# A change to a kernel

A Trainium2 kernel in raw Bass. Each change is traced through the code before it is run; then its result is given, and at the end why.

## The inputs

From the reference program:

~~~python
D_MODEL = 2048
BATCH = 1
SEQ = 256
DEPTH = 1
DEC_BATCH = 8
DEC_SEQ = 1
PAST_LEN = 1024
PAGE_SIZE = 128
EPS = 1e-6
NEG_INF = -1e30
F32 = jnp.float32
POOL_WINDOWS = (2, 4, 8, 16)
POOL_GROUP = D_MODEL // 8
POOL_WIDTH = POOL_GROUP * len(POOL_WINDOWS)
POOL_HIST = max(POOL_WINDOWS) - 1
DIL_CONFIGS = ((128, 1), (512, 4), (2048, 16))
N_DIL = len(DIL_CONFIGS)
DIL_HEAD_DIM = 128
DIL_HEADS = D_MODEL // 256
DIL_WIDTH = DIL_HEADS * DIL_HEAD_DIM
DIL_BLOCK = 128
GLA_HEADS = 4
GLA_KEY_WIDTH = D_MODEL // 2
GLA_VAL_WIDTH = D_MODEL
GLA_DK = GLA_KEY_WIDTH // GLA_HEADS
GLA_DV = GLA_VAL_WIDTH // GLA_HEADS
GLA_RANK = 16
GLA_TAU = 16.0
GLA_CHUNK = 64
N_BRANCH = 3
COL_SIZES = (POOL_WIDTH,) + (DIL_WIDTH,) * (3 * N_DIL) + (GLA_KEY_WIDTH, GLA_KEY_WIDTH, GLA_VAL_WIDTH, GLA_VAL_WIDTH, GLA_RANK, N_BRANCH * D_MODEL)
N_IN = sum(COL_SIZES)
REL_BUCKETS = 32
REL_MAX_DIST = 2048
N_REL_HEADS = N_DIL * DIL_HEADS
MEM_LEN = 256
X_HEADS = 4
D_FF = 11 * D_MODEL // 4
~~~

The reference program's inputs, by name, type and shape:

~~~text
x_prompt: float32 [1, 256, 2048]
x_sample: float32 [8, 1, 2048]
state_pool: float32 [1, 8, 15, 1024]
cache_dil1_kv: float32 [1, 8, 128, 2, 8, 128]
cache_dil2_kv: float32 [1, 8, 512, 2, 8, 128]
cache_dil3_kv: float32 [1, 8, 1024, 2, 8, 128]
state_gla: float32 [1, 8, 4, 256, 512]
cache_mem_kv: float32 [1, 8, 256, 2, 4, 256]
state_ffn_conv: float32 [1, 8, 2, 11264]
mem_prompt: float32 [1, 256, 2048]
rel_bias: float32 [32, 24]
norm_mix_pre: float32 [1, 2048]
norm_mix_post: float32 [1, 2048]
w_in: float32 [1, 2048, 22544]
pool_w: float32 [1, 4, 256, 256]
pool_scale: float32 [1, 1024]
gla_w_a2: float32 [1, 16, 1024]
gla_b_a: float32 [1, 1024]
gla_norm: float32 [1, 2048]
w_br_pool: float32 [1, 1024, 2048]
w_br_dil: float32 [1, 1024, 2048]
w_br_gla: float32 [1, 2048, 2048]
w_mix_out: float32 [1, 2048, 2048]
norm_x_pre: float32 [1, 2048]
norm_x_post: float32 [1, 2048]
norm_mem: float32 [1, 2048]
w_xq: float32 [1, 2048, 1024]
w_xkv: float32 [1, 2048, 2048]
w_xo: float32 [1, 1024, 2048]
norm_ffn_pre: float32 [1, 2048]
norm_ffn_post: float32 [1, 2048]
w_up: float32 [1, 2048, 11264]
conv_w: float32 [1, 3, 11264]
conv_b: float32 [1, 11264]
w_down: float32 [1, 5632, 2048]
~~~

## The kernel

This version passes the check below. Parts that the changes do not touch are left out, as marked.

~~~python
from contextlib import ExitStack
import numpy as np
import concourse.bass as bass
from concourse import mybir
from concourse.alu_op_type import AluOpType as ALU
F32 = mybir.dt.float32
F32R = mybir.dt.float32r
ACT = mybir.ActivationFunctionType
AX = mybir.AxisListType
ds = bass.ds
P = 128
D = 2048
# ... lines 13 to 51 left out
    def at(self, name, body=0):
        return self.sem, body * self.n + (self.n + self.names.index(name) + 1)
# ... lines 54 to 73 left out
    def before(self, b, i=0):
        return self.evac[b], i * self.outs.count(b) + (self.base[b] + 1)
def build(nc, A):
    with ExitStack() as ctx:
# ... lines 78 to 85 left out
        def at(name, shape, off, dt=F32):
            return nc.alloc_sbuf_tensor_at(name, shape, dtype=dt, offset=off, align_bytes=8)
        TB = T * 4
        W_RAW, W_HI, W_LO = (region(RING * SLOT * 4) for _ in range(3))
        R_HH, R_HL = (region(KB * TB) for _ in range(2))
        R_YH, R_YL = (region(FH * TB) for _ in range(2))
        R_M = region(KB * TB)
        R_X = region(KB * TB)
        R_CONST = region(512 * 2 + 2048)
# ... lines 95 to 105 left out
        ident = at("identity", [P, P], R_CONST)
# ... lines 107 to 223 left out
        bank = [ctx.enter_context(nc.psum_tensor(f"bank{b}", [P, 512], F32)) for b in range(8)]
# ... lines 225 to 282 left out
        G_SET = steps("gpsimd_setup", "ident0 ident ones neg stat keep1 keep apart rows0")
# ... lines 284 to 295 left out
        A_GT = steps("scalar_gla_tail", " ".join(f"sd{b}_{t}" for b in range(NS) for t in range(2))
                     + " om0 om1 om2 om3 os sq root yh0 yh1 yh2 yh3")
        V_GT = steps("vector_gla_tail", "qm " + " ".join(f"sn{b}_{t}" for b in range(NS) for t in range(2))
# ... lines 299 to 311 left out
        V_PO = steps("vector_pool", "pos cinv " + " ".join(
            (f"l{g - 1} ua{g - 1} ub{g - 1} " if g else "") + " ".join(f"w{g}_{k}" for k in range(g + 1))
# ... lines 314 to 364 left out
        def x_names(names):
            return " ".join(f"{n}_{h}" for slot in X_SLOTS for w, h in slot for n in names.get(w, "").split())
# ... lines 367 to 374 left out
        xc_in = [[sem(f"mem_cache_{n}_{half}_loaded") for half in ("first", "second")] for n in "abc"]
# ... lines 376 to 383 left out
        V_H = steps("vector_conv_history", "h0 h1 h2 h3")
# ... lines 385 to 393 left out
        P_Y = steps("tensor_y", "c0 c1 c2 c3 c4 " + " ".join(f"y{c}" for c in range(4)))
        A_Y = steps("scalar_y", " ".join(f"y{c} z{c}" for c in range(4)))
        V_Y = steps("vector_y", "c0 c1 c2 c3 c4 " + " ".join(f"y{c}" for c in range(4)))
# ... lines 397 to 468 left out
        def turn(out, in_, rows):
            return nc.tensor.transpose(out, in_, ident[0:rows, 0:rows])
# ... lines 471 to 490 left out
        def _(sp):
# ... lines 492 to 619 left out
            for c in range(4):
                sp.wait_ge(*V_Y.at(f"y{c}"))
# ... lines 622 to 628 left out
        def _(pool):
            for s, n in credits:
                pool.sem_inc(s, n)
            nc.gpsimd.memset(ident[:, :], 0.0).then_inc(G_SET("ident0"), 1)
            pool.wait_ge(*G_SET.at("ident0"))
            nc.gpsimd.affine_select(out=ident[:, :], in_=ident[:, :], compare_op=ALU.not_equal, fill=1.0, base=0,
                                    pattern=[[-1, P]], channel_multiplier=1).then_inc(G_SET("ident"), 1)
# ... lines 636 to 771 left out
            for kind, h, user in (("v", 2, 1), ("k", 3, 2)):
                for half in range(2):
                    pool.wait_ge(*V_X.at(f"k{4 * half + 3}_{user}"))
# ... lines 775 to 787 left out
            pool.wait_ge(*V_Y.at("c4"))
# ... lines 789 to 793 left out
        def _(act):
# ... lines 795 to 907 left out
            def gla_tail(k, h):
                if k < 5:
                    for b in TAIL_SEQS[k]:
                        act.wait_ge(ss_in[b // 2 % 3], state_count(b // 2, h))
                        for t in range(2):
                            st = pair_state(b)[:, t, :]
                            nc.scalar.activation(st, st, ACT.Copy, scale=la[:, ds(h * 2 + t, 1), NP + b])\
                                .then_inc(A_GT(f"sd{b}_{t}"), 1)
# ... lines 916 to 1171 left out
            def x_piece(w, h):
# ... lines 1173 to 1175 left out
                if w == "sc":
# ... lines 1177 to 1179 left out
                    for m in range(2):
                        nc.scalar.activation(xp[:, m, :], bank[XP_BANKS[h]][:, m * NP:(m + 1) * NP], ACT.Exp, scale=1.0 / 16,
                                             bias=xst[:, 2 + m:3 + m], accum_out=xst[:, 4 + m:5 + m])\
                            .then_inc(A_X(f"e{m}_{h}"), 1)
# ... lines 1184 to 1202 left out
                if w == "po":
# ... lines 1204 to 1206 left out
                    for c in range(4):
                        rows = slice(32 * c, 32 * c + NS)
                        copy(xom[rows, :], bank[3][rows, 0:NP]).then_inc(A_X(f"om{c}_{h}"), 1)
# ... lines 1210 to 1255 left out
                        .then_inc(A_N[1](f"hi{t}"), 1)
                if c:
                    squares(c - 1)
            squares(7)
            act.wait_ge(*V_N[1].at("var2"))
            nc.scalar.activation(rstd[:, :], rstd[:, :], ACT.Sqrt).then_inc(A_N[1]("root2"), 1)
            for half, (up, up_e, down, down_e) in enumerate(PH_FFN):
                def conv(p, S, V, j, i, n, hi_first=False):
                    kind, q = j % 2, j // 2
                    col = half * FH + kind * FT
                    if hi_first:
                        split_hi(act, p, j, i)
                    if kind:
                        act.wait_ge(*V.at(f"u{j - 1}", i))
                        g = cg[:, q, :]
                        nc.scalar.activation(g, g, ACT.Gelu_apprx_tanh).then_inc(S(f"g{q}"), 1)
                    if V is V_F[half]:
                        before = V.at(f"lo{q}", i - 1)
                    else:
                        before = V_F[half].at("lo0", 6)
                    act.wait_ge(*before)
                    act.wait_ge(*p.saved(j, i))
                    c = (cg, cv)[kind][:, q, :]
                    nc.scalar.activation(c, sqr[:, j % 3, :], ACT.Identity, scale=param(PC_CW + 176 + col, n),
                                         bias=param(PC_CB + col, n)).then_inc(S(f"c{j}"), 1)
                    copy(unew[:, ds(n + col, 1), :], sqr[:, j % 3:j % 3 + 1, NP - 2:T]).then_inc(S(f"n{j}"), 1)
                    if kind:
                        act.wait_ge(*V.at(f"m{q}", i))
                        copy(y_hi[:, ds(n, 1), :], cv[:, q:q + 1, :]).then_inc(S(f"hi{q}"), 1)
                    if not hi_first:
                        split_hi(act, p, j, i)
                for j in range(6):
                    conv(up, A_F[half], V_F[half], j, 0, j // 2, half == 0 and j < 2)
                with act.Fori(1, 7) as i:
                    for j in range(6):
                        conv(up, A_F[half], V_F[half], j, i, i * 3 + j // 2)
                for j in range(2):
                    conv(up_e, A_FE[half], V_FE[half], j, 0, 21)
                def down_tile(p, S, k, i, n):
                    for r in range(2):
                        act.wait_ge(projected, p.c(2 * k + r, i) + 1)
                        if r and half == 0:
                            copy(merged[:, ds(n, 1), :], bank[p.outs[k]][:, None, 0:T]).then_inc(evac[p.outs[k]], 1)
                        if more(p, 2 * k + r, i):
                            split_hi(act, p, 2 * k + r, i)
                        if r and half == 1:
                            act.wait_ge(*p.saved(k, i))
                            act.wait_ge(*(V_OUT["down"].at(f"acc{k}", i - 1) if S == "down" else V_OUT["down"].at("acc0", 4)))
                            nc.scalar.activation(sqr[:, k:k + 1, :], merged[:, ds(n, 1), :], ACT.Square)\
                                .then_inc(A_OUT[S](f"sq{k}"), 1)
                with act.Fori(0, 4) as i:
                    for k in range(3):
                        down_tile(down, "down", k, i, i * 3 + k)
                for k in range(3):
                    down_tile(down, "down", k, 4, 12 + k)
                down_tile(down_e, "down_end", 0, 0, 15)
            norm(2, None)
            for c in range(4):
                act.wait_ge(*P_Y.at(f"y{c}"))
                copy(ytok[:, 0, c * 512:c * 512 + 512], bank[(3, 6)[c % 2]][:, :]).then_inc(A_Y(f"y{c}"), 1)
                copy(ytok_s[:, c * 512:c * 512 + 512], bank[(5, 0)[c % 2]][0:NS, :]).then_inc(A_Y(f"z{c}"), 1)
        @block.tensor
        def _(pe):
            pe.wait_ge(*G_SET.at("ident"))
            pe.wait_ge(par_loaded, 14 * 16)
            for g, (rows, c0) in enumerate([(P, 0), (104, P), (88, 232), (88, 320), (88, 408)]):
                mm = turn(bank[7][:, c0:c0 + rows], prow[0:rows, g, :], rows)
            mm.then_inc(P_SET("par"), 1)
            pe.wait_ge(bias_loaded, 32)
            pe.wait_ge(*G_SET.at("neg"))
            for g in range(3):
                nc.tensor.matmul(bank[3 + g][0:8, 0:383], relx[:, 8 * g:8 * g + 8], onehot[:, 383 * g:383 * g + 383],
                                 start=True, stop=True).then_inc(P_SET(f"tz{g}"), 1)
            off = 3 * 383
            at0 = 0
            for g in range(3):
                nc.tensor.matmul(bank[6][0:8, at0:at0 + DSLOTS[g]], relx[:, 8 * g:8 * g + 8],
                                 onehot[:, off + at0:off + at0 + DSLOTS[g]], start=True, stop=True)
                at0 += DSLOTS[g]
            for g in range(3):
# ... lines 1336 to 1341 stand in the diff
                return product(pe, PH_GA, 0, 0, 0, [H_BLOCKS[n]], first=n == 0, fresh=n == 0, last=n == KB - 1)
            for t in range(KB):
                if t == 0:
                    pe.wait_ge(*A_SET.at("sx2"))
                    pe.wait_ge(*V_SET.at("sx1"))
                if t < 4:
                    pe.wait_ge(*V_SET.at(("tz0", "tz1", "tz2", "sb")[t]))
                else:
                    pe.wait_ge(*V_SET.at(f"lo{t - 5}" if t > 4 else "par"))
                out = bank[3 + t % 5]
                turn(out[:, 0:P], xtok[:, 0, t * P:t * P + P], P)
                turn(out[:, P:NP], xtok[:, 1, t * P:t * P + P], P)
                turn(out[:, NP:T], xtok_s[:, t * P:t * P + P], NS).then_inc(P_SET(f"x{t}"), 1)
                if t >= 5:
                    gate_block(t - 5)
            for n in range(KB - 5, KB):
                mm = gate_block(n)
            mm.then_inc(projected, 1)
            def gla_head(h, tail):
                p = PH_GLA
                for j in range(12):
                    product(pe, p, j, j, h, H_BLOCKS).then_inc(projected, 1)
                    tail(j)
                    if j == 4:
                        pe.wait_ge(*V_GLA.at("ke1_1", h))
                        for m in range(2):
                            for t in range(2):
                                mm = turn(bank[3][:, m * NP + t * P:m * NP + t * P + P], g_kh[:, t, m * P:m * P + P], P)
                        mm.then_inc(P_GLA("t_kh"), 1)
                    if j == 5:
                        pe.wait_ge(*p.saved(3, h))
                        pe.wait_ge(*A_GLA.at("o0", h - 1))
                        for m in range(2):
                            for t in range(2):
                                nc.tensor.matmul(bank[4][:, m * P:m * P + P], g_kt[:, t, m * P:m * P + P],
                                                 g_qt[:, t, m * P:m * P + P], start=t == 0, stop=t == 1)
                        for m in range(2):
                            for t in range(2):
                                c = m * P + 64
                                mm = nc.tensor.matmul(bank[4][0:64, c:c + 64], g_kx[:, t, m, :],
                                                      g_qt[:, t, c:c + 64], start=t == 0, stop=t == 1)
                        mm.then_inc(P_GLA("a"), 1)
                    if j == 8:
                        pe.wait_ge(*p.saved(7, h))
                        pe.wait_ge(*V_GLA.at("S1_1", h - 1))
                        for m in range(2):
                            for v in range(4):
                                mm = turn(bank[6 + m][:, v * P:v * P + P], g_vT[:, v, m * P:m * P + P], P)
                            mm.then_inc(P_GLA(f"t_v{m}"), 1)
                        pe.wait_ge(*V_GT.at("var", h - 1))
                        for v in range(4):
                            mm = turn(bank[5][0:NS, v * P:v * P + P], g_vT[:, v, NP:T], P)
                        mm.then_inc(P_GLA("t_vs"), 1)
                    def intra(m, name):
                        for v in range(4):
                            mm = nc.tensor.matmul(bank[4 + m][:, v * P:v * P + P], g_vtok[:, m, v * P:v * P + P],
                                                  g_at[:, m, :], start=v == 0, stop=False, skip_group_check=True)
                        mm.then_inc(P_GLA(name), 1)
                    def inter(name):
                        for v in range(4):
                            for t in range(2):
                                mm = nc.tensor.matmul(bank[5][:, v * P:v * P + P], g_S[:, t, v * P:v * P + P],
                                                      g_qt[:, t, P:NP], start=False, stop=v == 3 and t == 1,
                                                      skip_group_check=True)
                        mm.then_inc(P_GLA(name), 1)
                    def update(m, name):
                        for t in range(2):
                            mm = nc.tensor.matmul(bank[6 + t][:, :], g_khtok[:, m, t * P:t * P + P], g_vtok[:, m, :],
                                                  start=True, stop=True)
                        mm.then_inc(P_GLA(name), 1)
                    if j == 9:
                        pe.wait_ge(*V_GLA.at("vtok1", h))
                        pe.wait_ge(*G_GLA.at("mask", h))
                        intra(0, "o0a")
                        update(0, "u0")
                    if j == 10:
                        pe.wait_ge(*A_GLA.at("vs", h))
                        intra(1, "o1a")
                        pe.wait_ge(*V_GLA.at("S0_1", h))
                        inter("i1")
# ... lines 1422 to 1500 left out
            def dil_tail(k, h, last=False):
# ... lines 1502 to 1527 left out
                if k == 6:
                    pe.wait_ge(*V_DT.at("sn", h))
                    for g in range(3):
                        n = DSLOTS[g]
                        mm = nc.tensor.matmul(bank[7][0:n, NS * g:NS * g + NS], ssamp[:, g * P:g * P + n],
                                              ident[0:NS, 0:NS], start=True, stop=True)
# ... lines 1534 to 1665 left out
            def spread(h, n):
# ... lines 1667 to 1671 left out
                mm.then_inc(P_X(f"sp{n}_{h}"), 1)
            def x_piece(w, h):
# ... lines 1674 to 1702 left out
                if w in ("ka", "kb"):
                    for n in ((0, 1) if w == "ka" else (2, 3)):
                        if n < 2:
                            pe.wait_ge(*V_X.at(f"ql_{h}"))
                            if h:
                                pe.wait_ge(*V_X.at(f"k{2 * n + 5}_{h - 1}"))
                        else:
                            pe.wait_ge(*V_X.at(f"k{2 * (n - 2) + 1}_{h}"))
                        spread(h, n)
                if w == "sm":
                    pe.wait_ge(*V_X.at(("ql_0", "ql_2", "ql_2", "ql_3")[h]))
                    pe.wait_ge(*V_X.at(f"k7_{h}"))
                    if h:
                        pe.wait_ge(*A_X.at(("qt_2", "ps_1", "pt_2")[h - 1]))
                    for mt in range(2):
                        mm = turn(bank[7][0:NS, mt * P:mt * P + P], xsct[:, mt, :], P)
                    mm.then_inc(P_X(f"sct_{h}"), 1)
                if w == "ps":
                    pe.wait_ge(*V_X.at(f"sn_{h}"))
                    for mt in range(2):
                        mm = nc.tensor.matmul(bank[7][:, 256 + mt * NS:264 + mt * NS], ssx[:, mt * P:mt * P + P],
                                              ident[0:NS, 0:NS], start=True, stop=True)
                    mm.then_inc(P_X(f"ps_{h}"), 1)
                if w == "po":
                    pe.wait_ge(*A_X.at(f"ps_{h}"))
                    pe.wait_ge(*(A_X.at(("pt_1", "xo_1", "pt_3")[h - 1]) if h else V_XT.at("x12")))
                    for half in range(2):
                        pe.wait_ge(*x_loaded_cache("v", h, half))
                    for b in range(NS):
                        for mt in range(2):
                            r = 32 * (2 * (b % 2) + mt)
                            mm = nc.tensor.matmul(bank[3][r:r + NS, 0:NP], xps[:, mt, b, :], x_buffer("v", h)[:, b, mt, :],
                                                  start=b < 2, stop=b >= NS - 2)
                    mm.then_inc(P_X(f"po_{h}"), 1)
                if w == "pv":
                    pe.wait_ge(*A_X.at(f"om3_{h}"))
                    if h == 0:
                        pe.wait_ge(*V_X.at("sel"))
                    for t in range(2):
                        mm = nc.tensor.matmul(bank[3][:, 272 + t * NS:280 + t * NS], xom[:, t * P:t * P + P], xsel[:, :],
                                              start=True, stop=True)
                    mm.then_inc(P_X(f"pv_{h}"), 1)
                if w == "oo":
                    pe.wait_ge(*V_KV.at(f"t{9 + 2 * h}"))
                    pe.wait_ge(*A_X.at(f"pt_{h}"))
                    pe.wait_ge(*V_X.at(("k7_3", "k7_3", "ol_0", "ol_1")[h]))
                    for t in range(2):
                        for mt in range(2):
                            e0 = h * NP + t * P
                            mm = nc.tensor.matmul(bank[O_BANKS[h]][:, t * NP:(t + 1) * NP], kvtok2[:, mt, e0:e0 + P],
                                                  xpT[h][:, mt, :], start=mt == 0, stop=mt == 1)
                    mm.then_inc(P_X(f"o_{h}"), 1)
            def xo_part(p, j, r, i, k0, n, **how):
                return product(pe, p, j, 2 * j + r, i, over(o_hi, o_lo, n, r * P + k0 * 2 * P, k0, 2 * P), fresh=r == 0,
                               first=k0 == 0, last=k0 + n == 8, **how)
            for u, work in enumerate(X_SLOTS):
                if u < 8:
                    product(pe, PH_XQ, u, u, 0, H_BLOCKS, each=None if u else lambda n: V_N[0].at(f"lo{n}"))\
                        .then_inc(projected, 1)
                    if u < KA:
                        kv_turn(u)
                elif u - 8 < KB - KA:
                    product(pe, PH_KB, u - 8, u - 8, 0, MEM_BLOCKS, cols=NP).then_inc(projected, 1)
                    if u > 8:
                        kv_turn(u - 9 + KA)
                elif u - 8 == KB - KA:
                    kv_turn(KB - 1)
                for w, h in work:
                    x_piece(w, h)
                if u == X_EARLY:
                    for j, r in ((0, 0), (0, 1), (1, 0)):
                        xo_part(PH_XO, j, r, 0, 0, 6, each=lambda n: V_X.at(f"ols_{n // 2}"))
            def xo_slot(p, j, i):
                for r in range(2):
                    mm = xo_part(p, j, r, i, 0, 8)
                mm.then_inc(projected, 1)
            pe.wait_ge(*V_X.at("ols_3"))
            for r in range(2):
                mm = xo_part(PH_XO, 0, r, 0, 6, 2)
            mm.then_inc(projected, 1)
            xo_part(PH_XO, 1, 0, 0, 6, 2)
            xo_part(PH_XO, 1, 1, 0, 0, 8).then_inc(projected, 1)
            xo_slot(PH_XO, 2, 0)
            with pe.Fori(1, 2) as i:
                for j in range(3):
                    xo_slot(PH_XO, j, i)
            xo_slot(PH_XO_E, 0, 0)
            pe.wait_ge(hr_in, 16)
            for c in range(4):
                for r in range(4):
# ... lines 1793 to 1799 stand in the diff
                nc.tensor.matmul(bank[7][r:r + 32, 0:T], ones[:, 0:32], square(t), start=t < 4, stop=t >= KB - 4)\
                    .then_inc(P_N[1](f"s{t}"), 1)
            def up_block(j, n):
                return product(pe, PH_FFN[0][0], j, j, 0, [H_BLOCKS[n]], fresh=n == 0, first=n == 0, last=n == KB - 1)
            LAG = 10
            pe.wait_ge(*V_N[1].at("var"))
            for n in range(KB):
                pe.wait_ge(*V_N[1].at(f"lo{n}"))
                for j in range(2):
                    mm = up_block(j, n)
                    if n == KB - 1:
                        mm.then_inc(projected, 1)
                if n >= 5:
                    square_sum(n - 5)
                if n >= LAG:
                    up_block(2, n - LAG)
            for t in range(KB - 5, KB):
                square_sum(t)
            for n in range(KB - LAG, KB):
                if n == KB - LAG + 2:
                    pe.wait_ge(*V_N[1].at("four"))
                    nc.tensor.matmul(bank[7][:, 0:T], ones[:, :], acc[:, :], start=True, stop=True).then_inc(P_N[1]("all"), 1)
                mm = up_block(2, n)
            mm.then_inc(projected, 1)
            for half, (up, up_e, down, down_e) in enumerate(PH_FFN):
                for j in range(0 if half else 3, 6):
                    product(pe, up, j, j, 0, H_BLOCKS).then_inc(projected, 1)
                with pe.Fori(1, 7) as i:
                    for j in range(6):
                        product(pe, up, j, j, i, H_BLOCKS).then_inc(projected, 1)
                for j in range(2):
                    product(pe, up_e, j, j, 0, H_BLOCKS).then_inc(projected, 1)
                def down_slot(p, k, r, i):
                    product(pe, p, 2 * k + r, k, i, over(y_hi, y_lo, FH // 2, 0, r * FH // 2), first=r == 0,
                            last=r == 1).then_inc(projected, 1)
                pe.wait_ge(*V_F[half].at("lo2", 6))
                for k in range(3):
                    for r in range(2):
                        if k == 0 and r == 1:
                            pe.wait_ge(*V_FE[half].at("lo0"))
                        down_slot(down, k, r, 0)
                with pe.Fori(1, 5) as i:
                    for k in range(3):
                        for r in range(2):
                            down_slot(down, k, r, i)
                if half == 1:
                    for c in range(5):
                        for r in range(2):
                            mm = turn(bank[3 + c][0:2 * FT, r * P:r * P + P], unew[:, :, 2 * c + r], P)
# ... lines 1849 to 1855 stand in the diff
                if c >= 2:
                    pe.wait_ge(*A_Y.at(f"z{c - 2}"))
                    pe.wait_ge(*V_Y.at(f"y{c - 2}"))
                else:
                    pe.wait_ge(*V_Y.at("c4"))
                    pe.wait_ge(*V_N[2].at("var"))
                for t in range(4):
                    for m in range(2):
                        turn(bank[(a, b)[m]][:, t * P:t * P + P], xres[:, 4 * c + t, m * P:m * P + P], P)
                    mm = turn(bank[z][0:NS, t * P:t * P + P], xres[:, 4 * c + t, NP:T], P)
                mm.then_inc(P_Y(f"y{c}"), 1)
        @block.vector
        def _(dve):
            dve.wait_ge(x_loaded, 48)
            dve.wait_ge(*G_SET.at("stat"))
            nc.vector.tensor_tensor_reduce(out=junk[1][:, :], in0=xtok[:, 1, :], in1=xtok[:, 1, :], scale=1.0, scalar=0.0,
                                           op0=ALU.mult, op1=ALU.add, accum_out=stat[:, 1:2]).then_inc(V_SET("sq1"), 1)
            dve.wait_ge(*V_SET.at("sq1"))
            dve.wait_ge(*A_SET.at("sq2"))
            nc.vector.tensor_scalar(stat[:, 3:6], stat[:, 0:3], 1.0 / D, EPS, ALU.mult, ALU.add).then_inc(V_SET("var"), 1)
            dve.wait_ge(*A_SET.at("root"))
            nc.vector.reciprocal(stat[:, 9:12], stat[:, 6:9]).then_inc(V_SET("rstd"), 1)
            dve.wait_ge(*V_SET.at("rstd"))
            nc.vector.tensor_scalar(xtok[:, 1, :], xtok[:, 1, :], stat[:, 10:11], None, ALU.mult).then_inc(V_SET("sx1"), 1)
            dve.wait_ge(*P_SET.at("par"))
            nc.vector.tensor_copy(par[:, 0:PC_END], bank[7][:, 0:PC_END]).then_inc(V_SET("par"), 1)
            for g in range(3):
                dve.wait_ge(*P_SET.at(f"tz{g}"))
                nc.vector.tensor_copy(toep[:, g, 0:383], bank[3 + g][0:8, 0:383]).then_inc(V_SET(f"tz{g}"), 1)
            dve.wait_ge(*P_SET.at("sb"))
            nc.vector.tensor_copy(sbias_all[:, 0:SSEEN + 3], bank[6][0:8, 0:SSEEN + 3]).then_inc(V_SET("sb"), 1)
            def first_lo(c):
                for n, half in enumerate(HALVES):
                    dve.wait_ge(hi_ready, 2 * c + 1 + n)
                    nc.vector.tensor_tensor(w_lo[:, c, half], raw[:, c, half], w_hi[:, c, half].bitcast(F32),
                                            ALU.subtract).then_inc(lo_ready, 1)
            for t in range(KB):
                dve.wait_ge(*A_SET.at(f"hi{t}"))
                nc.vector.scalar_tensor_tensor(out=h_lo[:, t, :], in0=bank[3 + t % 5][:, 0:T],
                                               scalar=param(PC_MIXPRE, t), in1=h_hi[:, t, :].bitcast(F32),
                                               op0=ALU.mult, op1=ALU.subtract).then_inc(V_SET(f"lo{t}"), 1)
                if t in (0, 9):
                    first_lo(t // 9)
            first_lo(2)
            dve.wait_ge(*G_SET.at("ident"))
            nc.vector.tensor_reduce(g_sel[:, :], ident[:, :].rearrange("p (c r) -> p r c", r=32)[:, 0:NS, :], AX.X, ALU.add)\
                .then_inc(V_SET("sel"), 1)
            split_lo(dve, PH_GA, 0)
            for t in range(8):
                dve.wait_ge(*P_PRE.at(f"z{t}"))
                nc.vector.tensor_scalar(la[:, t, :], bank[3 + t % 4][:, 0:T], param(PC_BA, t), None, ALU.add)\
                    .then_inc(V_PRE(f"z{t}"), 1)
            def log_decay(n):
                z = la[:, DEC[n], :]
                dve.wait_ge(*A_PRE.at(f"ln{n}"))
                nc.vector.scalar_tensor_tensor(out=z, in0=z, scalar=0.0, in1=gtmp[:, DEC[n], :],
                                               op0=ALU.min, op1=ALU.subtract).then_inc(V_PRE(f"min{n}"), 1)
                dve.wait_ge(*V_PRE.at(f"min{n}"))
                nc.vector.tensor_scalar(z, z, 1.0 / 16, None, ALU.mult).then_inc(V_PRE(f"scale{n}"), 1)
                dve.wait_ge(*V_PRE.at(f"scale{n}"))
                for t in range(DEC[n].start, DEC[n].stop):
                    nc.vector.tensor_tensor_scan(la[:, t, 0:NP], scan_keep[:, :], la[:, t, 0:NP], 0.0,
                                                 ALU.mult, ALU.add).then_inc(V_PRE(f"scan{t}"), 1)
            def later_heads(j):
                if j == 6:
                    log_decay(1)
            dve.wait_ge(*G_SET.at("keep"))
            log_decay(0)
            def gla_head(h, tail):
                p = PH_GLA
                for j in range(12):
                    ps = bank[p.outs[j]]
                    dve.wait_ge(projected, p.c(j, h) + 1)
                    if j == 0:
                        dve.wait_ge(*A_GLA.at("dec", h))
                    if j < 2:
                        nc.vector.tensor_scalar(g_qs[:, ds(h * 2 + j, 1), :], ps[:, None, NP:T], 1.0 / 16, None,
                                                ALU.mult).then_inc(V_GLA(f"qs{j}"), 1)
                        nc.vector.scalar_tensor_tensor(out=g_qt[:, j, :], in0=ps[:, 0:NP], scalar=1.0 / 16,
                                                       in1=g_qt[:, j, :], op0=ALU.mult, op1=ALU.mult)\
                            .then_inc(evac[p.outs[j]], 1)
                    elif j < 4:
# ... lines 1938 to 1945 left out
                        for m in range(2):
                            nc.vector.tensor_scalar(kh_in_chunks[:, m, 0, :], g_kx[:, t, m, :],
                                                    g_dec[:, t, 2 * m + 1:2 * m + 2], None, ALU.mult)\
                                .then_inc(V_GLA(f"ke{t}_{m}"), 1)
# ... lines 1950 to 1983 left out
            def gla_tail(k, h):
# ... lines 1985 to 1989 left out
                if k < 5:
                    for b in TAIL_SEQS[k]:
                        dve.wait_ge(vb_in[b // 2 % 2], h * 32 + (b // 4 * 16 + 16))
                        dve.wait_ge(*A_GT.at(f"sd{b}_1", h))
                        for t in range(2):
                            st = pair_state(b)[:, t, :]
                            nc.vector.scalar_tensor_tensor(out=st, in0=g_vb[:, b % 4, :],
                                                           scalar=g_ks[:, ds(h * 2 + t, 1), b], in1=st,
                                                           op0=ALU.mult, op1=ALU.add).then_inc(V_GT(f"sn{b}_{t}"), 1)
# ... lines 1999 to 2084 left out
            def dil_tail(k, h):
# ... lines 2086 to 2107 left out
                if k == 5:
# ... lines 2109 to 2127 left out
                    for g in range(3):
                        nc.vector.tensor_scalar(pdiag[:, g, :], ident[0:NS, 0:NS], ssamp[:, SSEEN + g:SSEEN + g + 1],
# ... lines 2130 to 2137 left out
            nc.vector.tensor_reduce(dsel[:, :], ident[:, :].rearrange("p (c r) -> p r c", r=32)[:, 0:NS, :], AX.X, ALU.add)\
# ... lines 2139 to 2209 left out
            for j in range(8):
# ... lines 2211 to 2220 left out
                for k in range(g + 1):
                    if k:
                        dve.wait_ge(*V_PO.at(f"w{g}_{k - 1}"))
                    first, by = (2 << k) - 1, 1 << k
                    nc.vector.tensor_tensor(wsum[k % 2][:, :, first:UW], src[:, :, first:UW],
                                            src[:, :, first - by:UW - by], ALU.add).then_inc(V_PO(f"w{g}_{k}"), 1)
                    src = wsum[k % 2]
                dve.wait_ge(*V_PO.at(f"w{g}_{g}"))
# ... lines 2229 to 2289 left out
            def y_rows(c):
                dve.wait_ge(*P_Y.at(f"y{c}"))
                nc.vector.tensor_copy(ytok[:, 1, c * 512:c * 512 + 512], bank[(4, 7)[c % 2]][:, :]).then_inc(V_Y(f"y{c}"), 1)
# ... lines 2293 to 2342 left out
            nc.vector.tensor_reduce(xsel[:, :], ident[:, :].rearrange("p (c r) -> p r c", r=32)[:, 0:NS, :], AX.X, ALU.add)\
                .then_inc(V_X("sel"), 1)
            nc.vector.tensor_copy(xhot[:, :], ident[0:NS, 0:NS]).then_inc(V_X("hot"), 1)
# ... lines 2346 to 2351 left out
            def x_piece(w, h):
# ... lines 2353 to 2356 left out
                if w == "sc":
# ... lines 2358 to 2365 left out
                    for m in range(2):
                        nc.vector.tensor_scalar(xp[:, m, :], xp[:, m, :], xst[:, 6 + m:7 + m], None, ALU.mult)\
                            .then_inc(V_X(f"n{m}_{h}"), 1)
# ... lines 2369 to 2374 left out
                if w in ("ka", "kb"):
                    for n in ((0, 1) if w == "ka" else (2, 3)):
                        dve.wait_ge(*P_X.at(f"sp{n}_{h}"))
                        for k in range(2):
# ... lines 2379 to 2383 left out
                            ins.then_inc(V_X(f"k{b}_{h}"), 1)
# ... lines 2385 to 2466 left out
            for half, (up, up_e, down, down_e) in enumerate(PH_FFN):
# ... lines 2468 to 2528 left out
                if half == 1:
                    for c in range(5):
                        dve.wait_ge(*P_Y.at(f"c{c}"))
                        nc.vector.tensor_copy(newtok[:, 2 * c:2 * c + 2, :],
                                              bank[3 + c][0:2 * FT, 0:NP].rearrange("p (r e) -> p r e", e=P))\
                            .then_inc(V_Y(f"c{c}"), 1)
# ... lines 2535 to 2564 left out
def kernel(**inputs):
# ... lines 2566 to 2577 left out
    return tuple(r.results[0][f"out_{name}"] for name, _ in _OUTS)
~~~

## The check

Each version is built for the chip and then run in the instruction-level simulator with its race detector on. The run must end, and the outputs must be finite and agree with the reference within bounds. A version can fail by a data race, a semaphore race, a deadlock, NaN or inf, wrong values, a read of memory that it has not written, or a refusal by the build. The simulator fills memory that was never written with NaN and refuses most reads of bytes that still belong to an earlier tile.

## Change 1, to the kernel above

~~~diff
--- before.py
+++ after.py
@@ -1336,6 +1336,9 @@
                 mm = nc.tensor.matmul(bank[6][0:8, SSEEN + g:SSEEN + g + 1], relx[:, 8 * g:8 * g + 8],
                                       onehot[:, off + SSEEN + g:off + SSEEN + g + 1], start=True, stop=True)
             mm.then_inc(P_SET("sb"), 1)
+            def keep_busy(n):
+                for _ in range(n):
+                    nc.tensor.matmul(bank[6][:, 0:P], ident[:, :], ident[:, :], start=True, stop=True)
             H_BLOCKS = over(h_hi, h_lo)
             def gate_block(n):
                 pe.wait_ge(*V_SET.at(f"lo{n}"))
@@ -1793,7 +1796,9 @@
                     mm = turn(bank[3 + c][:, r * 2 * FT:(r + 1) * 2 * FT], hrows[:, 4 * c + r, :], 2 * FT)
                 mm.then_inc(P_H(f"h{c}"), 1)
             xo_slot(PH_XO_E, 1, 0)
+            keep_busy(7)
             norm(1, V_OUT["xo_end"].at("acc3"))
+            keep_busy(22)
             def square_sum(t):
                 r = 32 * (t % 4)
                 pe.wait_ge(*A_N[1].at(f"q{t}"))
@@ -1849,7 +1854,9 @@
                         mm.then_inc(P_Y(f"c{c}"), 1)
                 for r in range(2):
                     down_slot(down_e, 0, r, 0)
+            keep_busy(6)
             norm(2, V_OUT["down_end"].at("acc0"))
+            keep_busy(24)
             for c in range(4):
                 pe.wait_ge(*V_N[2].at(f"x{4 * c + 3}"))
                 a, b, z = ((3, 4, 5), (6, 7, 0))[c % 2]
~~~

### Trace

1. The hunks in order.
   - Hunk 1 defines `keep_busy(n)`: n matmuls with `ident` as both operands, into `bank[6][:, 0:P]`, with `start=True, stop=True`. It has no wait and no increment.
   - Hunk 2 calls `keep_busy(7)` after `xo_slot(PH_XO_E, 1, 0)` and before `norm(1, ...)`, then `keep_busy(22)` after that norm.
   - Hunk 3 calls `keep_busy(6)` after the `down_e` slots and before `norm(2, ...)`, then `keep_busy(24)` after that norm and before the y transposes.

2. Operand legality. `ident` is `[P, P]` in F32, and `bank[6]` is a `[P, 512]` F32 PSUM tensor. K=128, M=128, N=128 gives 512 bytes per partition, inside one 2 KiB bank. Both operands are in SBUF and start at partition 0. No new space is taken. Legal.

3. Who writes `ident` before the read? The Pool engine does, with `then_inc(G_SET("ident"), 1)`, and the tensor queue opens with `pe.wait_ge(*G_SET.at("ident"))`. Later printed uses only read it. Closed.

4. First call, `keep_busy(7)`: what does bank 6 hold then? Just above, for c = 0..3 and r = 0..3, the code runs `turn(bank[3 + c][:, r * 2 * FT:(r + 1) * 2 * FT], hrows[:, 4 * c + r, :], 2 * FT)` and then `mm.then_inc(P_H(f"h{c}"), 1)`. The last trip, c=3, writes bank 6. The convolution columns `half * FH + kind * FT` and 22 tiles per half give FH=22 and FT=44. Each transpose is thus 88 columns wide, and the four fill columns 0:352. The new matmuls overwrite columns 0:128, which are transpose r=0 and part of r=1.

5. Who reads that result, and does a wait separate the reader from the new write? The steps `V_H = steps("vector_conv_history", "h0 h1 h2 h3")` name VectorE as the consumer; its copy lines are left out. No `V_H` wait is printed between the h3 transposes and `keep_busy(7)`. What stands between is `xo_slot(PH_XO_E, 1, 0)`, whose `product` body is left out.

6. Can that slot's hidden waits imply V_H h3? The xo slots run 0..2, 3..5 (the Fori with i=1), then E0 as 6 and E1 as 7. The first splits cover three ring slots (`first_lo(0)`, `(9)` via `t // 9`, `first_lo(2)`), and `split_hi` reloads ahead once a slot is used. With three slots, the weights of slot 7 follow slot 4's use. The output bank wait counts evacuations of that one output bank, an earlier slot's result. `P_H` h3 is issued after slot 6 on the tensor queue. A wait satisfied by slot 4's, or even slot 5's, work therefore cannot prove a VectorE read that begins only after h3. `V_OUT["xo_end"].at("acc3")` could imply it, but that is passed to `norm(1, ...)`, after the seven matmuls. The suspicion stands: a TensorE write into bank 6 is unordered with the VectorE read of bank 6. The time spent in slot 7 is no ordering.

7. The Trainium skill's PSUM page says TensorE writing while VectorE reads one bank and quadrant raises a collision and is not arbitrated. `start=True` also replaces the data, so a late reader would take identity values as history.

8. `keep_busy(22)` comes after the norm's acc3 wait. Whether the history copies precede acc3 on VectorE is in left-out lines. The following up slots belong to the same tensor queue, whose matmuls complete in program order. Nothing worse than step 6 is shown here.

9. Third hunk, `keep_busy(6)`. In half 1 the tensor queue writes `bank[3 + c][0:2 * FT, r * P:r * P + P]` for c = 0..4. With c=3 that is bank 6, rows 0:88, columns 0:256. VectorE reads it after `dve.wait_ge(*P_Y.at(f"c{c}"))` with `tensor_copy(newtok[:, 2 * c:2 * c + 2, :], bank[3 + c][0:2 * FT, 0:NP]...)` and increments `V_Y` c3. The two `down_e` slots are pieces 30 and 31. Their weights are split when 27 and 28 are used, before the c transposes. The tensor engine's wait on V_Y is `pe.wait_ge(*V_Y.at("c4"))`, inside the y loop, after both new calls. This repeats the pattern with both accesses printed: columns 0:128 are overwritten with no wait on c3.

10. `keep_busy(24)` against the y transposes: y1 writes bank 6 on the same queue after it, and overwrites all the columns it uses. The earlier `V_Y.at("c4")` wait still protects only the y writes. No separate new fault follows.

11. Ranking. Met first is `keep_busy(7)` against the VectorE read of the h3 history in bank 6; next is `keep_busy(6)` against the c3 copy. Neither has an ordering edge in the printed lines, and a race detector judges edges rather than durations. There is no new wait that could deadlock, and legality is clean. Wrong values would need a late reader, so the forecast is a data race on bank 6. The remaining doubt is the unseen body of `product`.

Verdict before the run: it fails with a data race (chance of passing: 10 in 100).

### Result

The version failed with a data race.

~~~text
PsumBankConflict: PSUM bank conflict (core 0): PE WRITE(bank6) and the earlier DVE READ(bank6) both use PSUM bank 6, partitions 0-31, and nothing orders them: the earlier instruction is DVE instruction #1508 and engine PE is only synchronized with DVE instructions through #1496.
Prior Instruction I-21233 : DVE TensorCopy wait:S[tensor_conv_history]>=8 out=[dt.float32@conv_history_193_set+1056:[[1408, 128], [1, 352]]] in=[dt.float32@bank6_set:[[512, 128], [1, 352]]]  update:S[vector_conv_history]++1
Current Instruction I-15564 :  PE Matmult out=[dt.float32@bank6_set:[[512, 128], [1, 128]]] in=[dt.float32@identity_58_set:[[128, 128], [1, 128]], dt.float32@identity_58_set:[[128, 128], [1, 128]]] start_tensor_calc=True stop_tensor_calc=True tile_size=(128, 128) tile_position=(0, 0) 
~~~

## Trying a fix

Steps 5 and 6 found it: `keep_busy(7)` writes `bank6`, which VectorE's h3 copy (#1508) reads, while PE is synchronized only through #1496. Step 9's `keep_busy(6)` repeats it against c3. A repair can make PE wait for each copy before its first filler write.

~~~diff
--- before.py
+++ after.py
@@ -1797,4 +1797,5 @@
                 mm.then_inc(P_H(f"h{c}"), 1)
             xo_slot(PH_XO_E, 1, 0)
+            pe.wait_ge(*V_H.at("h3"))
             keep_busy(7)
             norm(1, V_OUT["xo_end"].at("acc3"))
@@ -1855,4 +1856,5 @@
                 for r in range(2):
                     down_slot(down_e, 0, r, 0)
+            pe.wait_ge(*V_Y.at("c3"))
             keep_busy(6)
             norm(2, V_OUT["down_end"].at("acc0"))
~~~

Each wait names the increment attached to the last VectorE read of bank 6 before the filler. PE has already issued the transposes and projection slots, and the h3 read ran before the filler in the failing run, so a deadlock is unlikely. Later `V_Y` increments follow c3 on the same queue. The remaining risk is a left-out use of bank 6 inside `norm`, though the printed norm sums use bank 7. Chance of passing: 86 in 100.

The patched version passed the check.

The check reports no race with both waits in; the patched version was not run on a chip. The patch cures the fault by an ordering edge and keeps all four filler calls. It gives up overlap of `keep_busy(7)` and `keep_busy(6)` with those copies. The h3 wait was never run without the c3 wait. Another place, not run, is a filler bank outside the 3 to 7 that the two transpose loops use, if its last reader is ordered.

## Why change 1 failed

The deciding rule is the skill's: PSUM is guarded by bank and quadrant, and a read by one engine and a write by another there must be ordered; here the read has to come first, because the filler overwrites what it reads. Before the change, no bank 6 write is printed between the history transposes and `norm(1, ...)`, so the copy met no printed filler. A chip would be exposed too: the Trainium skill's PSUM page calls this a collision that is not arbitrated. The intervening slot may hide it, but does not order it (not run).

The trace in hindsight. The verdict of a data race was right. Steps 4 to 6 decided it. Step 6 is loose in "`first_lo(0)`, `(9)` via `t // 9`": 9 is the trip, its argument is 9 // 9 = 1, and the calls are 0, 1, 2. Step 6 also rested on the unseen body of `product` and a guessed reload rule; the synchronization bound in the message settles that doubt for slot 7. Step 9's second fault has no run of its own, and its claim that the weights of pieces 30 and 31 are split before the c transposes rests on left-out lines: the patched version adds both waits together, so its pass does not show that the second fault would have been reported.

To carry over. When filler matmuls are added, list the last access by each other engine to the PSUM bank and quadrants they write, and find ahead of the filler a wait on that access or on something ordered after it; a wait that follows the filler, such as one handed to the next norm, does not count.
